# A change to a kernel

A Trainium2 kernel in raw Bass. Each change is traced through the code before it is run; then its result is given, and at the end why.

## The inputs

From the reference program:

~~~python
D_MODEL = 1024
BATCH = 1
SEQ = 128
DEPTH = 4
DEC_BATCH = 1
DEC_SEQ = 256
PAST_LEN = 128
GRID_W = 64
N_MIXERS = 3
N_ATTN_LAYERS = (DEPTH + 2) // 3
N_CONV_LAYERS = (DEPTH + 1) // 3
N_HGRN_LAYERS = DEPTH // 3
N_MOD = 9
N_NORMS = 6
D_FF = 2816
FFN_RES = 0.5
ATTN_HEADS = 16
ATTN_KV_HEADS = 4
ATTN_GROUPS = ATTN_HEADS // ATTN_KV_HEADS
HEAD_DIM = 64
ATTN_DIM = ATTN_HEADS * HEAD_DIM
WINDOW = 128
BLOCK = 128
ATTN_SCALE = HEAD_DIM ** -0.5
ROPE_BASE = 10000.0
ROPE_PAIRS_PER_AXIS = HEAD_DIM // 4
CONV_WIDTH = 3
HGRN_HEADS = 8
HGRN_DK = 128
HGRN_DV = D_MODEL // HGRN_HEADS
HGRN_FD = HGRN_HEADS * HGRN_DK
CHUNK = 16
EPS = 1e-6
kernel_name = 'hybrid_diffusion_prefix_trunk_step'
_drawn_inputs = setup_inputs
def setup_inputs(seed: int = 0) -> dict:
    key = jax.random.key(seed)
    ks = jax.random.split(key, 24)
    nrm = lambda k, shape, s: jax.random.normal(k, shape, jnp.float32) * s
    D = D_MODEL
    qkv_dim = ATTN_DIM + 2 * ATTN_KV_HEADS * HEAD_DIM
    return {
        'x_prompt': nrm(ks[0], (BATCH, SEQ, D), 1.0),
        'x_sample': nrm(ks[1], (DEC_BATCH, DEC_SEQ, D), 1.0),
        'cache_k': nrm(ks[2], (DEC_BATCH, N_ATTN_LAYERS, PAST_LEN, ATTN_KV_HEADS, HEAD_DIM), 1.0),
        'cache_v': nrm(ks[3], (DEC_BATCH, N_ATTN_LAYERS, PAST_LEN, ATTN_KV_HEADS, HEAD_DIM), 1.0),
        'state_hgrn': nrm(ks[4], (DEC_BATCH, N_HGRN_LAYERS, 2, HGRN_HEADS, HGRN_DK, HGRN_DV), 0.5),
        'c': nrm(ks[5], (DEC_BATCH, D), 1.0),
        'c_ctx': nrm(ks[6], (D,), 1.0),
        'w_ada': nrm(ks[7], (DEPTH, D, N_MOD * D), 0.5 * D ** -0.5),
        'b_ada': nrm(ks[8], (DEPTH, N_MOD * D), 0.01),
        'norm_g': 1.0 + nrm(ks[9], (DEPTH, N_NORMS, D), 0.05),
        'w_ffn_in': nrm(ks[10], (DEPTH, 2, D, 2 * D_FF), D ** -0.5),
        'w_ffn_out': nrm(ks[11], (DEPTH, 2, D_FF, D), D_FF ** -0.5),
        'w_attn_qkv': nrm(ks[12], (N_ATTN_LAYERS, D, qkv_dim), D ** -0.5),
        'w_attn_o': nrm(ks[13], (N_ATTN_LAYERS, ATTN_DIM, D), ATTN_DIM ** -0.5),
        'attn_sink': nrm(ks[14], (N_ATTN_LAYERS, ATTN_HEADS), 1.0),
        'w_conv_in': nrm(ks[15], (N_CONV_LAYERS, D, 3 * D), D ** -0.5),
        'conv_w': nrm(ks[16], (N_CONV_LAYERS, CONV_WIDTH, D), CONV_WIDTH ** -0.5),
        'conv_b': nrm(ks[17], (N_CONV_LAYERS, D), 0.01),
        'w_conv_out': nrm(ks[18], (N_CONV_LAYERS, D, D), D ** -0.5),
        'w_hgrn_in': nrm(ks[19], (N_HGRN_LAYERS, D, 3 * HGRN_FD + 2 * D), D ** -0.5),
        'hgrn_lb': nrm(ks[20], (2, DEPTH, HGRN_FD), 1.0),
        'hgrn_norm_g': 1.0 + nrm(ks[21], (N_HGRN_LAYERS, HGRN_DV), 0.05),
        'w_hgrn_out': nrm(ks[22], (N_HGRN_LAYERS, D, D), D ** -0.5),
    }
def setup_inputs(seed=0):
    import zlib
    import numpy as np
    out = dict(_drawn_inputs(seed))
    spreads = {}
    factors = {'state_hgrn': 8.0, 'attn_sink': 8.0, 'conv_b': 22.205, 'hgrn_norm_g': 17.066}
    for name, (base, spread) in spreads.items():
        noise = np.random.default_rng([zlib.crc32(name.encode()), seed]).standard_normal(out[name].shape)
        drawn = base * np.exp(spread * noise) if base else spread * noise
        out[name] = jnp.asarray(drawn.astype(out[name].dtype))
    for name, factor in factors.items():
        out[name] = (out[name] * factor).astype(out[name].dtype)
    return out
~~~

## The kernel

This version passes the check below. Parts that the changes do not touch are left out, as marked.

~~~python
from contextlib import ExitStack
import numpy as np
import concourse.bass as bass
from concourse import mybir
F32 = mybir.dt.float32
F32R = mybir.dt.float32r
I32 = mybir.dt.int32
ALU = mybir.AluOpType
ACT = mybir.ActivationFunctionType
AX_X = mybir.AxisListType.X
P = 128
D = 1024
DC = D // P
TP, TS = 128, 256
T = TP + TS
# ... lines 16 to 20 left out
HEADS, KVH, HD = 16, 4, 64
EPS = 1e-6
GROUPS = ((0, TP), (TP, T))
# ... lines 24 to 80 left out
def build(nc, ins, outs, n_sub=12):
# ... lines 82 to 103 left out
    QKV_CHUNKS = [DC, DC + 1, 0, DC + 2, DC + 3] + list(range(1, DC))
# ... lines 105 to 114 left out
    def mixer_blocks(s):
        if sub_kind[s] == "attn":
            w_in, w_out = W["w_attn_qkv"][s // 9], W["w_attn_o"][s // 9]
            mine = [Phase(s, "qkv", 3, lambda i, j: col_block(w_in, QKV_CHUNKS[4 * i + j] * P))]
        elif sub_kind[s] == "conv":
# ... lines 120 to 175 left out
    def mod_cols(u):
        return slice(u * DC, (u + 1) * DC)
# ... lines 178 to 247 left out
    psum = [psum_stack.enter_context(nc.psum_tensor(f"bank{n}", [P, 512], F32)) for n in range(8)]
    sem_stack = ExitStack()
    def sem(name):
        return sem_stack.enter_context(nc.semaphore(name))
    raw_landed = [sem(f"raw_landed{n}") for n in range(RAW)]
    w_hi_made, w_lo_made, block_done = sem("w_hi_made"), sem("w_lo_made"), sem("block_done")
    bank_free = [sem(f"bank_free{n}") for n in range(4)]
    a_read, b_read, h2_hi_made, h2_lo_made = sem("a_read"), sem("b_read"), sem("h2_hi_made"), sem("h2_lo_made")
    ada_landed = [sem(f"ada_landed{n}") for n in range(DC // 2)]
    ada_first_in = [sem(f"ada_first_in{n}") for n in range(2 * DC)]
    fold_made, sums_made = sem("fold_made"), sem("sums_made")
    ada_used, rows_copied, rows_made = sem("ada_used"), sem("rows_copied"), sem("rows_made")
    ada_turned, mods_made = sem("ada_turned"), sem("mods_made")
    s_ready, g_ready, cols_step = sem("s_ready"), sem("g_ready"), sem("cols_step")
    g_written, g_landed = sem("g_written"), sem("g_landed")
    acc_done, squares_made, og_made, o_var_made, o_r_made = (
        sem("acc_done"), sem("squares_made"), sem("og_made"), sem("o_var_made"), sem("o_r_made"))
    h_lo_last, y_made, y_var_made, y_r_made, hn_made, hn_turned = (
        sem("h_lo_last"), sem("y_made"), sem("y_var_made"), sem("y_r_made"), sem("hn_made"), sem("hn_turned"))
    hf_low, hf_high = sem("hf_low"), sem("hf_high")
    h_low_made, h_high_made, h_lo_made = sem("h_low_made"), sem("h_high_made"), sem("h_lo_made")
    consts_in, consts_set = sem("consts_in"), sem("consts_set")
    vec_in, x_in = sem("vec_in"), sem("x_in")
    turn_done, turn_copied_v, turn_copied_a = sem("turn_done"), sem("turn_copied_v"), sem("turn_copied_a")
    cond_made = sem("cond_made")
    out_stored = sem("out_stored")
    def stores_until(s):
        return 2 * sub_kind[:s].count("attn")
    def need(eng, signal, n):
        if n > 0:
            eng.wait_ge(signal, n)
# ... lines 279 to 285 left out
    mix_hi_made, o_lo_made = sem("mix_hi_made"), sem("o_lo_made")
# ... lines 287 to 292 left out
    SCALE = HD ** -0.5
# ... lines 294 to 296 left out
    vt = put("vt", [P, NT, KVH * HD])
    pt2 = put("pt2", [P, KEYS])
    kc = put("kc", [P, KVH, P])
    vc = put("vc", [P, KVH * HD])
# ... lines 301 to 304 left out
    kc_raw = put("kc_raw", [P, KVH, 2, HD])
# ... lines 306 to 312 left out
    k_new = put("k_new", [P, KVH * HD])
    soft = put("soft", [P, 2, 16])
    rope_tmp = put("rope_tmp", [P, 2, TS])
    rot_m = attn_k[:, 0:P]
    dup_m = [attn_k[:, P * (1 + g):P * (2 + g)] for g in range(2)]
    duprot_m = [attn_k[:, P * (3 + g):P * (4 + g)] for g in range(2)]
    cos_t = attn_k[:, 5 * P:5 * P + TS]
    sin_t = attn_k[:, 5 * P + TS:5 * P + 2 * TS]
# ... lines 321 to 326 stand in the diff
    prob_made, soft_step, p_normed, pt_done = sem("prob_made"), sem("soft_step"), sem("p_normed"), sem("pt_done")
    pt_copied_v, pt_copied_a, pv_done = sem("pt_copied_v"), sem("pt_copied_a"), sem("pv_done")
    qkv_taken = sem("qkv_taken")
    def attn_number(s):
        return s // 9
    put = pool_of(span)
    conv_z = put("conv_z", [P, DC, T])
    conv_r = put("conv_r", [P, DC, T])
    conv_step = sem("conv_step")
# ... lines 336 to 365 left out
    def level_cols(lv):
        return slice(NT * 32 * (1 + lv % 2), NT * 32 * (2 + lv % 2))
    def evacuated(eng, s, p):
        bank = hgrn_bank(p)
# ... lines 370 to 373 left out
    def per_slot(name):
        return [sem(f"{name}{z}") for z in range(2)]
    mask_in, lb_step, sig_made = sem("mask_in"), sem("lb_step"), sem("sig_made")
# ... lines 377 to 390 left out
    def sp_core_start(sp, s):
# ... lines 392 to 400 left out
        elif sub_kind[s] == "hgrn":
            sp_hgrn_start(sp, s)
    def sp_core(sp, s):
# ... lines 404 to 408 left out
        elif sub_kind[s] == "hgrn":
            sp_hgrn_core(sp, s)
    def pe_core(pe, s):
        for x in range(4):
            pe.wait_ge(bank_free[x], use_end[s][x] + 1)
    ROPE_ORDER = [("k", 0), ("k", 1), ("q", 0), ("k", 2), ("k", 3)] + [("q", j) for j in range(1, DC)]
    FIRST_ROPES = 5
    Q_AT = {j: ROPE_ORDER.index(("q", j)) for j in range(DC)}
    def qkv_bank(p):
# ... lines 418 to 423 stand in the diff
    def pe_attn(pe, s, first_two, in_block, out_part):
        mm = nc.tensor.matmul
        a, mi, b0 = attn_number(s), mixer_number(s), first_block[s]
        taken = len(QKV_CHUNKS) * a
        def turn_cache():
            pe.wait_ge(attn_in, 16 * 5 * (a + 1))
            for g in range(KVH):
# ... lines 431 to 433 left out
        def turn_values():
            pe.wait_ge(qkv_taken, taken + 5)
# ... lines 436 to 443 left out
        def dup(g):
            if g == 0:
                pe.wait_ge(qkv_taken, taken + 1)
            elif g == 1:
                pe.wait_ge(attn_turn_copied, 4 * a + 1)
            else:
                pe.wait_ge(qkv_taken, taken + 2)
                pe.wait_ge(k_dup_copied, KVH * a + g - 1)
            mm(psum[4 + (g + 1) % 2][:, 0:T], dup_m[g % 2], qkv[:, DC + g // 2, :], start=True,
# ... lines 453 to 461 stand in the diff
            stat, src = (duprot_m[i % 2], DC + i // 2) if kind == "k" else (rot_m, i)
            mm(psum[rope_bank(n)][:, 0:TS], stat, qkv[:, src, TP:T], start=True, stop=True).then_inc(rope_rot, 1)
        def scores(j):
            g = 2 * j // (HEADS // KVH)
            pe.wait_ge(rope_add, ROPE * a + Q_AT[j] + 1)
            pe.wait_ge(k_dup_copied, KVH * a + g + 1)
            if j == 0:
                pe.wait_ge(qkv_taken, taken + 5)
            else:
                pe.wait_ge(score_read, HEADS * a + 2 * j)
            halves = [slice(0, HD), slice(HD, P)]
            q = [[qkv[half, j, t * P:(t + 1) * P] for t in range(NT)] for half in halves]
            for x, half in enumerate(halves):
                mm(psum[2 * x][:, 0:TS], q[x][1], kd[half, g, TP:T], start=True, stop=True)
            for x, half in enumerate(halves):
                mm(psum[2 * x + 1][:, 0:TS], q[x][2], kd[half, g, TP:T], start=True, stop=True)
# ... lines 478 to 481 left out
            for x, half in enumerate(halves):
                mm(psum[2 * x][:, T:T + P], q[x][0], kd[half, g, 0:TP], start=True, stop=True).then_inc(score_done, 1)
# ... lines 484 to 495 left out
        def values(c):
# ... lines 497 to 499 left out
            if c == 0:
                pe.wait_ge(rope_sin, ROPE * a + FIRST_ROPES)
            else:
                pe.wait_ge(mix_hi_made, DC * mi + c)
            cols = slice(g * HD, (g + 1) * HD)
            key = [vt[:, 1, cols], vt[:, 2, cols], vc[:, cols]]
            for x in range(2):
                lo = HD * x
                mm(psum[6][lo:lo + HD, 0:P], vt[:, 0, cols], pt[(2 * c + x) % 3][:, 3 * P:4 * P], start=True,
                   stop=True, tile_position=(0, lo))
            for blk in range(2):
                for k in range(3):
                    kt = 4 * blk + k
                    for x in range(2):
                        lo = HD * x
                        last = mm(psum[6][lo:lo + HD, (1 + blk) * P:(2 + blk) * P], key[k],
# ... lines 516 to 522 left out
        pe.wait_ge(qkv_taken, taken + 1)
        rotate(0)
        rotate(1)
        in_block(b0 + 3, qkv_bank(3))
        dup(1)
        rotate(2)
        dup(2)
        rotate(3)
        pe.wait_ge(qkv_taken, taken + 1)
        in_block(b0 + 4, qkv_bank(4))
        dup(3)
# ... lines 534 to 546 stand in the diff
                turn_probs(2 * j - 1)
            scores(j + 1)
        turn_probs(HEADS - 4)
        values(DC - 3)
        turn_probs(HEADS - 3)
        pe.wait_ge(score_read, HEADS * (a + 1))
        out_part(0, range(2))
# ... lines 554 to 561 left out
    def act_attn(act, s, split):
        A = nc.scalar.activation
        a, mi, b0 = attn_number(s), mixer_number(s), first_block[s]
        def take(p):
            act.wait_ge(block_done, b0 + p + 1)
            A(qkv[:, QKV_CHUNKS[p], :], psum[qkv_bank(p)][:, 0:T], ACT.Copy).then_inc(qkv_taken, 1)
        def copy_cache():
            act.wait_ge(attn_turned, 3 * a + 1)
            A(kc[:, :, :].rearrange("p g s -> p (g s)"), psum[4][:, :], ACT.Copy).then_inc(attn_turn_copied, 1)
        def copy_values():
            act.wait_ge(attn_turned, 3 * a + 2)
            A(vt[:, 0:2, :].rearrange("p n d -> p (n d)"), psum[4][:, :], ACT.Copy).then_inc(attn_turn_copied, 1)
            act.wait_ge(attn_turned, 3 * a + 3)
            A(vt[:, 2, :], psum[5][:, 0:2 * P], ACT.Copy).then_inc(attn_turn_copied, 1)
            A(k_new[:, :], psum[5][:, 2 * P:4 * P], ACT.Copy).then_inc(attn_turn_copied, 1)
        def copy_key(g):
            act.wait_ge(k_dup_done, KVH * a + g + 1)
            A(kd[:, g, :], psum[4 + (g + 1) % 2][:, 0:T], ACT.Copy).then_inc(k_dup_copied, 1)
        def copy_probs(h):
            act.wait_ge(pt_done, HEADS * a + h + 1)
            if h >= 3:
                act.wait_ge(pv_done, DC * a + (h - 3) // 2 + 1)
# ... lines 584 to 589 stand in the diff
                act.wait_ge(pt_done, HEADS * a + h - 2)
            neg = soft[:, h % 2, 3:6]
            for g in range(3):
                seg = slice(SEG_AT[g], SEG_AT[g] + SEG[g])
                A(pr[h % 3][:, seg], sm[:, h % 2, seg], ACT.Exp, bias=neg[:, g:g + 1], scale=SCALE,
                  accum_out=soft[:, h % 2, 6 + g:7 + g])
            A(soft[:, h % 2, 9:12], neg, ACT.Exp, bias=sink[:, h:h + 1]).then_inc(prob_made, 1)
        def output(c):
            act.wait_ge(pv_done, DC * a + c + 1)
            act.wait_ge(o_lo_made, DC * mi + c - 1 + CREDIT)
            A(tmp[:, 2 + c % 2, :], psum[6][:, 0:T], ACT.Copy)
            A(o_hi[:, c, :], psum[6][:, 0:T], ACT.Copy).then_inc(mix_hi_made, 1)
# ... lines 602 to 609 left out
        take(3)
        copy_key(1)
        copy_key(2)
        split(b0 + 9)
        take(4)
        copy_key(3)
        split(b0 + 10)
# ... lines 617 to 622 stand in the diff
                copy_probs(2 * j - 2)
            probs(2 * j + 1)
            if j >= 2:
                output(j - 2)
            if j >= 1:
                copy_probs(2 * j - 1)
            split(b0 + 11 + j)
# ... lines 630 to 632 left out
        copy_probs(HEADS - 3)
        probs(HEADS - 1)
        copy_probs(HEADS - 2)
        output(DC - 2)
        copy_probs(HEADS - 1)
        output(DC - 1)
    def dve_attn(dve, s, split):
# ... lines 640 to 650 stand in the diff
            if h >= 2:
                dve.wait_ge(prob_made, n - 1)
            x = h % 2
            for g in range(3):
                seg = slice(SEG_AT[g], SEG_AT[g] + SEG[g])
                src = psum[2 * x][:, seg] if g < 2 else psum[2 * x + 1][:, 0:T]
                last = V.tensor_tensor_reduce(sm[:, x, seg], src, band_t[:, seg], 1.0, sink8[:, h:h + 1],
# ... lines 658 to 660 left out
            V.tensor_scalar(soft[:, x, 3:6], soft[:, x, 0:3], -SCALE, None, ALU.mult).then_inc(neg_made, 1)
# ... lines 662 to 666 left out
        def normalize(h):
# ... lines 668 to 673 left out
            for g in range(3):
                seg = slice(SEG_AT[g], SEG_AT[g] + SEG[g])
                last = V.tensor_scalar(pr[h % 3][:, seg], pr[h % 3][:, seg], soft[:, x, 12 + g:13 + g], None, ALU.mult)
# ... lines 677 to 679 left out
        rope(0)
        rope(1)
        split(b0 + 8)
        rope(2)
        rope(3)
        split(b0 + 9)
        rope(4)
        dve.wait_ge(sink8_made, a + 1)
        for j in range(DC - 1):
# ... lines 689 to 696 stand in the diff
        maxima(HEADS - 2)
        maxima(HEADS - 1)
        copy_probs(HEADS - 3)
        normalize(HEADS - 2)
        split(b0 + 17)
        normalize(HEADS - 1)
        copy_probs(HEADS - 1)
        dve.wait_ge(out_stored, 16 * stores_until(s + 1))
    def gp_attn(gp, s):
        G = nc.gpsimd
# ... lines 707 to 716 stand in the diff
                            ALU.subtract).then_inc(o_lo_made, 1)
        gp.wait_ge(attn_in, 16 * 5 * (a + 1))
        G.tensor_scalar(sink8[:, :], sink[:, :], 1.0 / SCALE, None, ALU.mult).then_inc(sink8_made, 1)
        for n in range(FIRST_ROPES):
            cosine(n)
# ... lines 722 to 727 stand in the diff
        A = nc.scalar.activation
        ja, jb = 2 * half, 2 * half + 1
        block = ph.block0 + 4 * i
        if ph.kind == "conv_z":
            act.wait_ge(block_done, block + ja + 1)
            act.wait_ge(bank_free[jb], ph.use0[jb] + i + 1)
            A(tmp[:, half, :], psum[ja][:, 0:T], ACT.Copy).then_inc(bank_free[ja], 1)
    def dve_mix(dve, ph, i, half):
        V = nc.vector
        ja, jb = 2 * half, 2 * half + 1
        block = ph.block0 + 4 * i
        if ph.kind == "conv_z":
            c = 2 * i + half
            dve.wait_ge(bank_free[ja], ph.use0[ja] + i + 2)
            dve.wait_ge(block_done, block + jb + 1)
            V.tensor_tensor(conv_z[:, c, :], psum[jb][:, 0:T], tmp[:, half, :], ALU.mult).then_inc(bank_free[jb], 1)
# ... lines 744 to 747 left out
            V.tensor_scalar(r, z, tap(1), misc[:, bass.ds(CB + c, 1)], ALU.mult, ALU.add).then_inc(conv_step, 1)
            n = 5 * c + 1
            for q, (j, (lo, hi)) in enumerate([(0, g) for g in GROUPS] + [(2, g) for g in GROUPS]):
                dve.wait_ge(conv_step, n + (0 if q == 0 else q - 1))
                dst, src = (slice(lo + 1, hi), slice(lo, hi - 1)) if j == 0 else (slice(lo, hi - 1), slice(lo + 1, hi))
                V.scalar_tensor_tensor(out=conv_r[:, c, dst], in0=conv_z[:, c, src], scalar=tap(j),
                                       in1=conv_r[:, c, dst], op0=ALU.mult, op1=ALU.add).then_inc(conv_step, 1)
        elif ph.kind == "conv_g":
            for j in (ja, jb):
                c = 4 * i + j
                dve.wait_ge(block_done, block + j + 1)
# ... lines 759 to 761 left out
                V.tensor_tensor(tmp[:, j, :], psum[j][:, 0:T], conv_r[:, c, :], ALU.mult).then_inc(bank_free[j], 1)
                dve.wait_ge(bank_free[j], ph.use0[j] + i + 2)
                V.tensor_copy(o_hi[:, c, :], tmp[:, j, :]).then_inc(mix_hi_made, 1)
    def gp_mix(gp, ph, i):
        G = nc.gpsimd
        if ph.kind == "conv_g":
            for j in range(4):
                c = 4 * i + j
                gp.wait_ge(mix_hi_made, DC * mixer_number(ph.s) + c + 1)
                G.tensor_tensor(o_lo[:, c, :], tmp[:, j, :], o_hi[:, c, :].bitcast(F32),
                                ALU.subtract).then_inc(o_lo_made, 1)
    def gp_core(gp, s):
        if sub_kind[s] == "hgrn":
            gp_hgrn_core(gp, s)
        elif sub_kind[s] == "attn":
            gp_attn(gp, s)
# ... lines 778 to 788 left out
    def sp_hgrn_start(sp, s):
        sp.wait_ge(block_done, phases[s][0].block0 + 1)
# ... lines 791 to 793 left out
    def sp_hgrn_state_in(sp, i):
        for z in range(2):
            need(sp, o_done[z], i)
# ... lines 797 to 810 left out
    def pe_hgrn(pe, s, first_two, in_block, out_part):
        mm = nc.tensor.matmul
        ph = phases[s][0]
        def diagonal(z, i):
            pe.wait_ge(k_init[z], 2 * i + 2)
            pe.wait_ge(q_step[z], Q_STEPS * i + 2)
            need(pe, x_copied[z], i)
            for t in range(NT):
                for g in range(4):
                    rows = slice(t * P + 32 * g, t * P + 32 * g + 32)
# ... lines 821 to 824 left out
        def turn_v(z, i):
            evacuated(pe, s, SLOTS * i + 6 + z)
            need(pe, st_copied[z], i)
# ... lines 828 to 831 left out
        def level(z, i, lv):
# ... lines 833 to 837 left out
            if lv < LOW:
# ... lines 839 to 841 left out
                need(pe, merged[z], LOW * i + lv)
# ... lines 843 to 851 left out
            need(pe, o_step[z], i)
# ... lines 853 to 906 left out
        def step(i, k):
# ... lines 908 to 910 left out
            for z in range(2):
                if k < LEVELS:
                    level(z, i, k)
                elif k == LEVELS:
                    across(z, i)
                elif k == LEVELS + 1:
                    end_state(z, i)
            for z in range(2):
                if k == 0 and i > 0:
                    norm_sums(z, i - 1)
                elif k == 2 and i > 0:
                    norm_spread(z, i - 1)
                elif k == 3:
                    turn_v(z, i)
                elif k == LEVELS + 1:
# ... lines 926 to 946 left out
        for c in range(DC - TAIL):
            out_part(c, (1, 2))
            for z in range(2):
                if c == 0:
                    norm_sums(z, last_pair)
                elif c == 1:
                    norm_spread(z, last_pair)
    def act_lower_bound(act):
        A = nc.scalar.activation
        act.wait_ge(lb_step, 2)
        A(lb_exp[:, :, :, :], lb_exp[:, :, :, :], ACT.Exp).then_inc(lb_step, 1)
    def act_hgrn(act, s, split):
        A = nc.scalar.activation
# ... lines 960 to 962 left out
        def evacuate(p):
            kind, h = hgrn_block(p)
            bank = hgrn_bank(p)
            act.wait_ge(block_done, ph.block0 + p + 1)
            if kind == "v":
                A(hg_v[:, h, :], psum[bank][:, 0:T], ACT.Copy).then_inc(bank_free[bank], 1)
# ... lines 969 to 972 left out
        def keys(z, i):
            need(act, kr_turned[z], i)
            for d in range(DIRS):
                evacuated(act, s, SLOTS * i + 2 + 2 * d + z)
                A(hg_kr[z][:, d, :], hg_f[d][:, 2 * i + z, :], ACT.Identity, bias=ones[:, 0:1],
                  scale=-1.0).then_inc(k_init[z], 1)
        def weave(z, i, lv):
            if lv == 0:
                act.wait_ge(k_init[z], 2 * i + 2)
                need(act, scr_done[z], SCORE_STEPS * (i - 1) + 1 + LOW if i > 0 else 0)
# ... lines 983 to 985 left out
            A(hg_m[z][:, :], woven(hg_kr[z], 0, T, 1 << lv), ACT.Copy).then_inc(woven_made[z], 1)
        def diagonal(z, i):
            act.wait_ge(scr_done[z], SCORE_STEPS * i + 1)
            need(act, s_copied[z], 5 * i)
            A(hg_low[z][:, :, :].rearrange("p t q -> p (t q)"), psum[SCORE + z][:, 0:NT * 32],
              ACT.Copy).then_inc(diag_copied[z], 1)
        def values(z, i):
            act.wait_ge(v_turned[z], i + 1)
            A(hg_v[:, 2 * i + z, :], psum[BYTOKEN + z][:, 0:T], ACT.Copy).then_inc(vt_copied[z], 1)
        def scores(z, i):
            sc = hg_q[:, 2 * i + z, :]
            act.wait_ge(scr_done[z], SCORE_STEPS * i + 1 + LEVELS)
            A(sc, psum[OUT + z][:, 0:T], ACT.Copy).then_inc(s_copied[z], 1)
            act.wait_ge(merged[z], LOW * (i + 1))
            act.wait_ge(s_copied[z], 5 * i + 1)
            for g in range(4):
                rows = slice(32 * g, 32 * g + 32)
                A(sc[rows, :].rearrange("p (t q) -> p t q", t=NT)[:, :, rows], hg_low[z][rows, :, :],
                  ACT.Copy).then_inc(s_copied[z], 1)
        def far(z, i):
            act.wait_ge(kr_turned[z], i + 1)
            A(hg_f[1][:, 2 * i + z, 0:2 * P], psum[BYTOKEN + z][:, 0:2 * P], ACT.Copy).then_inc(kt_copied[z], 1)
            A(hg_f[0][:, 2 * i + z, 0:2 * P], psum[SCORE + z][:, 0:2 * P], ACT.Copy).then_inc(x_copied[z], 1)
        def end_state(z, i):
            act.wait_ge(st_done[z], i + 1)
            need(act, state_stored[z], 16 * i)
            A(hg_out[z][:, :, :].rearrange("p d v -> p (d v)"), psum[BYTOKEN + z][:, 0:2 * P],
              ACT.Copy).then_inc(st_copied[z], 1)
# ... lines 1014 to 1016 left out
        def high_part(z, i):
            act.wait_ge(o_step[z], i + 1)
            A(o_hi[:, 2 * i + z, :], tmp[:, 2 + z, :], ACT.Copy).then_inc(mix_hi_made, 1)
        def step(i, k):
            for z in range(2):
                if k == 0:
                    diagonal(z, i)
                elif k == 3:
                    values(z, i)
                elif k == LEVELS - 1:
                    scores(z, i)
                elif k == LEVELS:
                    far(z, i)
                elif k == LEVELS + 1:
                    end_state(z, i)
                elif k == LEVELS + 2 and i + 1 < PAIRS:
                    keys(z, i + 1)
                    weave(z, i + 1, 0)
            for z in range(2):
                if k == LEVELS + 1 and i >= 0:
                    squares(z, i)
                elif k == 3 and i > 0:
# ... lines 1039 to 1055 left out
    def dve_lower_bound(dve):
        V = nc.vector
# ... lines 1058 to 1063 left out
        V.tensor_tensor(lb_exp[:, :, :, :], row, cols(MAX).unsqueeze(2).to_broadcast([P, DIRS, DEPTH, HG]),
                        ALU.subtract).then_inc(lb_step, 1)
# ... lines 1066 to 1072 left out
        V.tensor_tensor(hg_lb[:, LOWER, :], hg_lb[:, TOP, :], hg_lb[:, SUM, :], ALU.mult).then_inc(lb_step, 1)
        dve.wait_ge(lb_step, 7)
        V.tensor_scalar(hg_lb[:, REST, :], hg_lb[:, LOWER, :], -1.0, 1.0, ALU.mult, ALU.add).then_inc(lb_step, 1)
    def dve_hgrn(dve, s, split):
        V = nc.vector
        mi = mixer_number(s)
        ph = phases[s][0]
        def evacuate(p):
# ... lines 1081 to 1085 left out
            if kind in ("ff", "fb"):
                d = 0 if kind == "ff" else 1
                V.tensor_scalar(hg_f[d][:, h, :], sig, hg_lb[:, 4, bass.ds(d * HG + h, 1)],
                                hg_lb[:, 3, bass.ds(d * HG + h, 1)], ALU.mult, ALU.add).then_inc(freed, 1)
            elif kind == "q":
                V.scalar_tensor_tensor(out=hg_q[:, h, :], in0=bank, scalar=P ** -0.5, in1=sig,
                                       op0=ALU.mult, op1=ALU.mult).then_inc(freed, 1)
            else:
                V.tensor_tensor(hg_g[:, h, :], bank, sig, ALU.mult).then_inc(freed, 1)
        def queries(z, i):
            need(dve, o_done[z], i)
            evacuated(dve, s, SLOTS * i + 4 + z)
            for d in range(DIRS):
                V.tensor_tensor(query(z, d), hg_q[:, 2 * i + z, :], hg_f[d][:, 2 * i + z, :],
                                ALU.mult).then_inc(q_step[z], 1)
        def level(z, i, lv):
# ... lines 1102 to 1106 left out
            for d in range(DIRS):
                part = halves(query(z, d), 1 << lv)[:, :, 1 - d]
                V.tensor_tensor(part, part, decay(z, d, h, lv, d), ALU.mult).then_inc(q_step[z], 1)
        def merge(z, i, lv):
            if lv == 0:
                dve.wait_ge(diag_copied[z], i + 1)
            need(dve, merged[z], LOW * i + lv)
# ... lines 1114 to 1116 left out
        def far(z, i):
# ... lines 1118 to 1120 left out
            for d in range(DIRS):
                part = query(z, d)[:, (2 - d) * P:(3 - d) * P]
                at = DECAYS[LEVELS - 1] + 1 + d
                V.tensor_scalar(part, part, hg_t[z][:, d, at:at + 1], None, ALU.mult).then_inc(q_step[z], 1)
        def gate(z, i):
# ... lines 1126 to 1129 left out
            V.scalar_tensor_tensor(out=tmp[:, 2 + z, :], in0=psum[OUT + z][:, 0:T], scalar=misc[:, NG:NG + 1],
                                   in1=hg_g[:, h, :], op0=ALU.mult, op1=ALU.mult).then_inc(o_gated[z], 1)
        def norm_variance(z, i):
            dve.wait_ge(o_var[z], i + 1)
            V.tensor_scalar(hg_r[z][:, 0:NT], psum[OUT + z][:, T:T + NT], 1.0 / P, EPS, ALU.mult,
                            ALU.add).then_inc(var_read[z], 1)
        def norm_diagonal(z, i):
            dve.wait_ge(root_made[z], i + 1)
            V.tensor_tensor(hg_v[:, 2 * i + z, :].rearrange("p (t q) -> p t q", t=NT),
                            ident.unsqueeze(1).to_broadcast([P, NT, P]),
                            hg_r[z][:, 4:4 + NT].unsqueeze(2).to_broadcast([P, NT, P]),
                            ALU.mult).then_inc(o_dg_made[z], 1)
        def norm_output(z, i):
            dve.wait_ge(o_spread[z], i + 1)
            dve.wait_ge(o_gated[z], i + 1)
            V.tensor_tensor(tmp[:, 2 + z, :], psum[OUT + z][:, 0:T], tmp[:, 2 + z, :], ALU.mult).then_inc(o_step[z], 1)
        def step(i, k):
# ... lines 1147 to 1149 left out
            for z in range(2):
                if k == 1 and i > 0:
                    norm_diagonal(z, i - 1)
                elif k == LEVELS:
                    far(z, i)
                elif k == LEVELS + 2 and i + 1 < PAIRS:
# ... lines 1156 to 1159 left out
            for z in range(2):
# ... lines 1161 to 1164 left out
                elif k == 2 and i > 0:
# ... lines 1166 to 1183 left out
    def gp_hgrn_core(gp, s):
        G = nc.gpsimd
        mi = mixer_number(s)
        gp.wait_ge(mods_made, units_end[s])
        def decays(z, i, lv):
            h = 2 * i + z
            if lv == 0:
                need(gp, q_step[z], Q_STEPS * i)
                gp.wait_ge(scr_done[z], SCORE_STEPS * i + 1)
                for d in range(DIRS):
                    f = hg_f[d][:, h, :].rearrange("p (n two) -> p n two", two=2)
                    G.tensor_tensor(hg_t[z][:, d, 0:DECAYS[1]], f[:, :, 0], f[:, :, 1],
                                    ALU.mult).then_inc(t_step[z], 1)
            else:
                gp.wait_ge(t_step[z], T_STEPS * i + 1 + lv)
                t = hg_t[z][:, :, DECAYS[lv - 1]:DECAYS[lv]].rearrange("p d (n two) -> p d n two", two=2)
                G.tensor_tensor(hg_t[z][:, :, DECAYS[lv]:DECAYS[lv + 1]], t[:, :, :, 0], t[:, :, :, 1],
                                ALU.mult).then_inc(t_step[z], 1)
        def level(z, i, lv):
            h = 2 * i + z
            if lv < LOW:
                gp.wait_ge(scr_done[z], SCORE_STEPS * i + 1)
                gp.wait_ge(woven_made[z], LOW * i + lv + 1)
            else:
                gp.wait_ge(scr_done[z], SCORE_STEPS * i + 2 + lv)
            need(gp, k_step[z], K_STEPS * i + 2 * lv)
            if lv > 0:
                gp.wait_ge(t_step[z], T_STEPS * i + 1 + lv)
            for d in range(DIRS):
                part = halves(hg_kr[z][:, d, :], 1 << lv)[:, :, d]
                G.tensor_tensor(part, part, decay(z, d, h, lv, 1 - d), ALU.mult).then_inc(k_step[z], 1)
        def norm_root(z, i):
            gp.wait_ge(var_read[z], i + 1)
            G.tensor_tensor(hg_r[z][:, 4:4 + NT], hg_r[z][:, 0:NT], m_half, ALU.pow).then_inc(root_made[z], 1)
        def low_part(z, i):
            h = 2 * i + z
            gp.wait_ge(mix_hi_made, DC * mi + h + 1)
            G.tensor_tensor(o_lo[:, h, :], tmp[:, 2 + z, :], o_hi[:, h, :].bitcast(F32),
                            ALU.subtract).then_inc(o_lo_made, 1)
        for i in range(PAIRS):
            for lv in range(LEVELS):
# ... lines 1225 to 1228 left out
                for z in range(2):
                    if lv == 0 and i > 0:
                        norm_root(z, i - 1)
                    elif lv == 3 and i > 0:
# ... lines 1233 to 1240 left out
    def tokens(t):
        return slice(t * P, (t + 1) * P)
# ... lines 1243 to 1247 left out
    def columns(n):
        return slice(n * D // 2, (n + 1) * D // 2)
# ... lines 1250 to 1252 left out
    def _(sp):
        def load_block(b):
            need(sp, w_lo_made, b - RAW + 1)
# ... lines 1256 to 1271 left out
        def read_gains(s):
            sp.wait_ge(g_written, 16 * (s + 1))
            need(sp, og_made, 2 * NT * s)
            src = g_dram[s:s + 1].rearrange("s g c p -> s (g c p)").to_broadcast([P, 2 * D])
            sp.dma_start(g_rows[:, :, :].rearrange("p g d -> p (g d)"), src).then_inc(g_landed, 16)
        def sub_layer(s):
# ... lines 1278 to 1283 left out
            for b in range(n_blocks(s)):
# ... lines 1285 to 1293 left out
                elif b == (3 if sub_kind[s] == "attn" else 12):
                    sp_core_start(sp, s)
                elif sub_kind[s] == "hgrn" and b % SLOTS == 4 and b > 2 * SLOTS:
# ... lines 1297 to 1337 left out
    def _(pe):
        mm = nc.tensor.matmul
        def in_block(b, bank):
# ... lines 1341 to 1348 left out
            last.then_inc(block_done, 1)
        def first_blocks(s, banks):
            b0, n = first_block[s], 2 * NT * (s + 1)
            for pair in range(DC // 2):
                pe.wait_ge(h_low_made if pair < 2 else h_high_made, n - 1 + pair % 2)
                rest = slice(P, T)
# ... lines 1355 to 1361 left out
            for half in (1, 0):
                pe.wait_ge(h_lo_made, (NT - 1) * (2 * (s + 1) - half))
                pe.wait_ge(h_lo_last, 2 * (s + 1) - half)
                for j, bank in enumerate(banks):
# ... lines 1366 to 1368 left out
                    if half == 0:
                        last.then_inc(block_done, 1)
# ... lines 1371 to 1395 left out
        def out_block(s, c, b, tiles=range(NT)):
# ... lines 1397 to 1402 left out
            if t == NT - 1:
                last.then_inc(block_done, 1)
# ... lines 1405 to 1411 left out
        def out_tail(s, chunks, b):
# ... lines 1413 to 1415 left out
            for t in range(NT):
                for n, i in late_last if t == 0 else order:
# ... lines 1418 to 1422 left out
                    if t == NT - 1 and n == 1:
                        last.then_inc(block_done, 1)
                    elif i == TAIL - 1:
# ... lines 1426 to 1428 left out
            if e < N_SUB:
                turn_normed(e, 1)
                if sub_kind[s] == "ffn":
                    pe.wait_ge(a_read, FC * (ffn_number(s) + 1))
                    pe.wait_ge(b_read, FC * (ffn_number(s) + 1))
                    need(pe, mods_made, units_end[s])
# ... lines 1435 to 1446 left out
        def fold_columns(u, bank):
            pe.wait_ge(sums_made, sum_number[u])
            need(pe, mods_made, u)
# ... lines 1450 to 1485 left out
        def mixer(s):
# ... lines 1487 to 1499 left out
            for p in range(n_in):
                if p == 1:
                    first_blocks(s, (0, 1))
                elif p > 1:
# ... lines 1504 to 1524 left out
        for half in range(4):
            if half % 2 == 1:
                pe.wait_ge(rows_copied, half // 2 + 1)
            elif half > 0:
# ... lines 1529 to 1533 left out
            if half % 2 == 1:
                need(pe, mods_made, half // 2)
# ... lines 1536 to 1544 left out
    def _(act):
        A = nc.scalar.activation
        def split(b):
# ... lines 1548 to 1550 left out
            need(act, block_done, b - RING + 1)
            A(w_hi[:, b % RING, :], raw[:, b % RAW, :], ACT.Copy).then_inc(w_hi_made, 1)
        def ada_copy(half, bank):
# ... lines 1554 to 1556 left out
            A(ada_rows[:, :], psum[bank][:, 0:ADA_COLS], ACT.Copy).then_inc(rows_copied, 1)
        def ffn(s):
            b0, n0 = first_block[s], FC * ffn_number(s)
            split_to = 6
            for f in range(FC):
# ... lines 1562 to 1564 left out
                act.wait_ge(block_done, b0 + at_a(f) + 1)
# ... lines 1566 to 1589 left out
        def out_squares(e, t, n):
# ... lines 1591 to 1593 left out
            else:
                act.wait_ge(block_done, first_block[e])
# ... lines 1596 to 1659 left out
        def turn_copy(n, dst, src):
            act.wait_ge(turn_done, n + 1)
            A(dst, src, ACT.Copy).then_inc(turn_copied_a, 1)
# ... lines 1663 to 1681 left out
    def _(dve):
        V = nc.vector
        def split(b):
# ... lines 1685 to 1687 left out
            V.tensor_tensor(w_lo[:, b % RING, :], raw[:, b % RAW, :], w_hi[:, b % RING, :].bitcast(F32),
                            ALU.subtract).then_inc(w_lo_made, 1)
# ... lines 1690 to 1694 left out
        def fold_slab(u, k):
# ... lines 1696 to 1699 left out
            for g in range(2):
                slab, c, acc = ada_raw[:, n % (DC // 2), :], cond[:, k, g:g + 1], fold[:, g, :]
                if k == 0:
                    V.tensor_scalar(acc, slab, c, None, ALU.mult).then_inc(fold_made, 1)
# ... lines 1704 to 1712 left out
        def mod_add(u, bank, at=0):
# ... lines 1714 to 1717 left out
        def ffn(s):
# ... lines 1719 to 1721 left out
            for f in range(FC):
# ... lines 1723 to 1727 left out
                dve.wait_ge(block_done, b0 + at_b(f) + 1)
                need(dve, h2_lo_made, n0 + f - 1)
                V.tensor_tensor(tmp[:, 2 + f % 2, :], psum[7][:, 0:T], tmp[:, f % 2, :], ALU.mult).then_inc(b_read, 1)
                dve.wait_ge(b_read, n0 + f + 1)
                if f >= H2:
                    dve.wait_ge(block_done, b0 + at_o(f - H2) + 1)
# ... lines 1734 to 1762 left out
        def gated(e, t, n):
# ... lines 1764 to 1766 left out
            V.tensor_tensor(og[:, t % 2, columns(n)], psum[2 * t + n][:, :], g_rows[:, group_of(t), columns(n)],
                            ALU.mult).then_inc(og_made, 1)
# ... lines 1769 to 1781 left out
        def normed(e, t):
# ... lines 1783 to 1785 left out
            for n in range(2):
                V.tensor_scalar(hn[:, t % 2, columns(n)], y[:, t, columns(n)], y_r[:, t:t + 1], None,
                                ALU.mult).then_inc(hn_made, 1)
# ... lines 1789 to 1803 left out
        def lo_last(e, half):
# ... lines 1805 to 1807 left out
            V.tensor_tensor(h_lo[:, ks, tokens(t)], hf[:, t, ks, :], h_hi[:, ks, tokens(t)].bitcast(F32),
                            ALU.subtract).then_inc(h_lo_last, 1)
# ... lines 1810 to 1883 left out
    def _(gp):
        G = nc.gpsimd
        cols_n = [0]
        def scale_gains(s):
            gp.wait_ge(mods_made, 3 * s + 2)
# ... lines 1889 to 1892 left out
            G.tensor_tensor(s_cols[:, :, :], mod[:, mod_cols(3 * s + 1), :], g, ALU.mult).then_inc(cols_step, 1)
            gp.wait_ge(cols_step, n)
            G.tensor_tensor(s_cols[:, :, :], s_cols[:, :, :], g, ALU.add).then_inc(s_ready, 1)
        def out_gains(s):
            gp.wait_ge(mods_made, 3 * s + 3)
# ... lines 1898 to 1900 left out
            if s % 3 == 1:
                G.tensor_tensor(g_out[:, :, :], m, g, ALU.mult).then_inc(g_ready, 1)
                return
            n = cols_n[0] = cols_n[0] + 1
            G.tensor_tensor(g_out[:, :, :], m, g, ALU.mult).then_inc(cols_step, 1)
            gp.wait_ge(cols_step, n)
            G.tensor_scalar(g_out[:, :, :], g_out[:, :, :], 0.5, None, ALU.mult).then_inc(g_ready, 1)
# ... lines 1908 to 1911 left out
        def out_root(e, t):
            gp.wait_ge(o_var_made, NT * (e - 1) + t + 1)
            G.tensor_tensor(o_r[:, t:t + 1], o_var_t[:, t:t + 1], m_half[:, 0:1], ALU.pow).then_inc(o_r_made, 1)
        def y_root(e, t):
            gp.wait_ge(y_var_made, NT * e + t + 1)
            G.tensor_tensor(y_r[:, t:t + 1], y_var_t[:, t:t + 1], m_half[:, 0:1], ALU.pow).then_inc(y_r_made, 1)
        def lo_half(e, t, half):
            gp.wait_ge(h_high_made if half else h_low_made, 2 * (NT * e + t) + 2)
            ks = slice(4 * half, 4 * half + 4)
            G.tensor_tensor(h_lo[:, ks, tokens(t)], hf[:, t, ks, :], h_hi[:, ks, tokens(t)].bitcast(F32),
                            ALU.subtract).then_inc(h_lo_made, 1)
        def boundary(e):
# ... lines 1924 to 1930 left out
            elif e < N_SUB:
# ... lines 1932 to 1934 left out
                gp.wait_ge(h_high_made, 2 * (NT * e + NT - 2) + 2)
# ... lines 1936 to 1941 left out
        def ffn(s):
            n0 = FC * ffn_number(s)
            for f in range(FC):
                if f == FC - TAIL:
                    gains(s)
                gp.wait_ge(h2_hi_made, n0 + f + 1)
                G.tensor_tensor(h2_lo[:, f % H2, :], tmp[:, 2 + f % 2, :], h2_hi[:, f % H2, :].bitcast(F32),
                                ALU.subtract).then_inc(h2_lo_made, 1)
# ... lines 1950 to 1962 left out
        gp.sem_inc(o_lo_made, CREDIT)
        gp.wait_ge(turn_copied_a, 2)
        gp.wait_ge(turn_copied_v, 3)
        gp.wait_ge(consts_set, 2)
# ... lines 1967 to 1993 left out
~~~

## The check

Each version is built for the chip and then run in the instruction-level simulator with its race detector on. The run must end, and the outputs must be finite and agree with the reference within bounds. A version can fail by a data race, a semaphore race, a deadlock, NaN or inf, wrong values, a read of memory that it has not written, or a refusal by the build. The simulator fills memory that was never written with NaN and refuses most reads of bytes that still belong to an earlier tile.

## Change 1, to the kernel above

~~~diff
--- before.py
+++ after.py
@@ -321,6 +321,7 @@
     band_t = attn_k[:, 5 * P + 2 * TS:]
     ROPE = KVH + DC
     attn_in, attn_turned, attn_turn_copied = sem("attn_in"), sem("attn_turned"), sem("attn_turn_copied")
+    rope_swapped, rope_low = sem("rope_swapped"), sem("rope_low")
     rope_rot, k_dup_done, k_dup_copied = sem("rope_rot"), sem("k_dup_done"), sem("k_dup_copied")
     rope_cos, rope_sin, rope_add = sem("rope_cos"), sem("rope_sin"), sem("rope_add")
     sink8_made, score_done, score_read, neg_made = sem("sink8_made"), sem("score_done"), sem("score_read"), sem("neg_made")
@@ -418,6 +419,9 @@
         return p if p < 4 else 0 if p == 4 else 7
     def rope_bank(n):
         return 6 + n % 2 if n < FIRST_ROPES else 7
+    SWAPS = len(ROPE_ORDER) - FIRST_ROPES
+    def quarter(q):
+        return slice(32 * q, 32 * q + 32)
     def rope_dst(n):
         kind, i = ROPE_ORDER[n]
         return kd[:, i, TP:T] if kind == "k" else qkv[:, i, TP:T]
@@ -453,9 +457,7 @@
                stop=True).then_inc(k_dup_done, 1)
         def rotate(n):
             kind, i = ROPE_ORDER[n]
-            if n >= FIRST_ROPES:
-                pe.wait_ge(qkv_taken, taken + n + 1)
-            elif n >= 2:
+            if n >= 2:
                 pe.wait_ge(rope_sin, ROPE * a + n - 1)
                 if kind == "q":
                     pe.wait_ge(qkv_taken, taken + 3)
@@ -534,13 +536,16 @@
         rotate(4)
         scores(0)
         for j in range(DC - 1):
-            pe.wait_ge(rope_sin, ROPE * a + FIRST_ROPES + j - (1 if j == 0 else 0))
+            if j == 0:
+                pe.wait_ge(rope_sin, ROPE * a + FIRST_ROPES - 1)
+            else:
+                pe.wait_ge(rope_sin, ROPE * a + FIRST_ROPES + j)
+                pe.wait_ge(rope_swapped, SWAPS * a + j)
             in_block(b0 + FIRST_ROPES + j, 7)
             if j == 0:
                 turn_values()
             else:
                 turn_probs(2 * j - 2)
-            rotate(FIRST_ROPES + j)
             if j >= 2:
                 values(j - 2)
             if j >= 1:
@@ -584,6 +589,11 @@
             A(pt[h % 3][:, 0:512], psum[4][:, :], ACT.Copy).then_inc(pt_copied_a, 1)
             if h % 2 == 0:
                 A(pt[h % 3][:, 512:KEYS], psum[5][:, 0:KEYS - 512], ACT.Copy).then_inc(pt_copied_v, 1)
+        def swap(n):
+            need(act, rope_add, ROPE * a + n - 1)
+            for q in range(2, 4):
+                last = A(rope_tmp[quarter(q), n % 2, :], psum[7][quarter(q ^ 1), TP:T], ACT.Copy, scale=-1.0)
+            last.then_inc(rope_swapped, 1)
         def probs(h):
             act.wait_ge(neg_made, HEADS * a + h + 1)
             if h >= 3:
@@ -617,6 +627,7 @@
         for j in range(DC - 1):
             probs(2 * j)
             take(FIRST_ROPES + j)
+            swap(FIRST_ROPES + j)
             if j == 0:
                 copy_values()
             else:
@@ -640,11 +651,22 @@
         V = nc.vector
         a, b0 = attn_number(s), first_block[s]
         def rope(n):
-            dve.wait_ge(rope_rot, ROPE * a + n + 1)
+            dve.wait_ge(rope_rot, FIRST_ROPES * a + n + 1)
             V.tensor_tensor(rope_tmp[:, n % 2, :], psum[rope_bank(n)][:, 0:TS], sin_t, ALU.mult).then_inc(rope_sin, 1)
             dve.wait_ge(rope_cos, ROPE * a + n + 1)
             dve.wait_ge(rope_sin, ROPE * a + n + 1)
             V.tensor_tensor(rope_dst(n), rope_dst(n), rope_tmp[:, n % 2, :], ALU.add).then_inc(rope_add, 1)
+        def turned(n):
+            dve.wait_ge(block_done, b0 + n + 1)
+            for q in range(2):
+                last = V.tensor_tensor(rope_tmp[quarter(q), n % 2, :], psum[7][quarter(q ^ 1), TP:T],
+                                       sin_t[quarter(q ^ 1), :], ALU.mult)
+            last.then_inc(rope_sin, 1)
+        def rope_end(n):
+            dve.wait_ge(rope_cos, ROPE * a + n + 1)
+            dve.wait_ge(rope_sin, ROPE * a + n + 1)
+            dve.wait_ge(rope_low, SWAPS * a + n - FIRST_ROPES + 1)
+            V.tensor_tensor(rope_dst(n), rope_dst(n), rope_tmp[:, n % 2, :], ALU.subtract).then_inc(rope_add, 1)
         def maxima(h):
             n = HEADS * a + h
             dve.wait_ge(score_done, n + 1)
@@ -689,8 +711,9 @@
             maxima(2 * j)
             maxima(2 * j + 1)
             normalize(2 * j)
-            rope(FIRST_ROPES + j)
+            turned(FIRST_ROPES + j)
             split(b0 + 10 + j)
+            rope_end(FIRST_ROPES + j)
             if j >= 1:
                 copy_probs(2 * j - 1)
             normalize(2 * j + 1)
@@ -707,10 +730,17 @@
         a, mi = attn_number(s), mixer_number(s)
         def cosine(n):
             kind, i = ROPE_ORDER[n]
-            gp.wait_ge(rope_rot, ROPE * a + n + 1)
+            if n < FIRST_ROPES:
+                gp.wait_ge(rope_rot, FIRST_ROPES * a + n + 1)
+            else:
+                gp.wait_ge(qkv_taken, len(QKV_CHUNKS) * a + n + 1)
             if kind == "k":
                 gp.wait_ge(k_dup_copied, KVH * a + i + 1)
             G.tensor_tensor(rope_dst(n), rope_dst(n), cos_t, ALU.mult).then_inc(rope_cos, 1)
+        def sine_low(n):
+            gp.wait_ge(rope_swapped, SWAPS * a + n - FIRST_ROPES + 1)
+            low = rope_tmp[HD:P, n % 2, :]
+            G.tensor_tensor(low, low, sin_t[HD:P, :], ALU.mult).then_inc(rope_low, 1)
         def low_part(c):
             gp.wait_ge(mix_hi_made, DC * mi + c + 1)
             G.tensor_tensor(o_lo[:, c, :], tmp[:, 2 + c % 2, :], o_hi[:, c, :].bitcast(F32),
@@ -722,6 +752,7 @@
         for j in range(DC + 2):
             if j < DC - 1:
                 cosine(FIRST_ROPES + j)
+                sine_low(FIRST_ROPES + j)
             if j >= 2:
                 low_part(j - 2)
     def act_mix(act, ph, i, half):
~~~

### Trace

**Step 1. The diff, hunk by hunk.**
- Two semaphores are added, `rope_swapped` and `rope_low`.
- `SWAPS = 12 - 5 = 7`, and `quarter(q)` gives a 32-partition slice.
- `rotate`: the `n >= FIRST_ROPES` branch goes, with its wait `qkv_taken >= taken + n + 1`.
- PE loop: the guard of bank 7 before `in_block` changes, and `rotate(5+j)` goes.
- ACT `swap(n)`: bank 7 partitions 64..127, columns 128..383, negated and crossed into `rope_tmp[64:128, n%2]`. It is called after `take`.
- DVE: `rope` counts `rope_rot` from `FIRST_ROPES * a`. `turned` reads bank 7 partitions 0..63, and `rope_end` subtracts.
- DVE loop: `turned`, `split`, `rope_end`.
- GpSimd: `cosine` waits on `rope_rot` or `qkv_taken`. `sine_low` multiplies `rope_tmp[64:128]` by `sin_t[64:128]`, and is called after each late `cosine`.

**Step 2. Counts.** The remaining rotates are 0..4, so `rope_rot` rises 5 per attention layer, which matches `FIRST_ROPES * a + n + 1` in `rope` and in `cosine`. `rope_sin` rises 5 from `rope` plus 7 from `turned`, giving 12 = `ROPE` (4 + 8). `rope_add` rises 12 likewise. `rope_swapped` and `rope_low` rise 7 each. `qkv_taken` rises 12 per layer, the length of `QKV_CHUNKS`. With a = 1, n = 5: `rope_swapped >= 8` and `rope_low >= 8`, the first values of that layer. Each count comes from one engine, so no foreign increment can satisfy a wait.

**Step 3. Right chunk and right columns?** n = 5 is `("q", 1)`, and `QKV_CHUNKS[5]` is 1. n = 11 is `("q", 7)` and chunk 7. `qkv_bank(5..11)` is 7. Columns `TP:T` are 256 wide, as in `rope_tmp` and `sin_t`.

**Step 4. Signs.** Is the subtraction right? Let the sine table be s0 on quarter 0 and s1 on quarter 1. The old form added rot(x)*sin. The new low half gives out0 = x0 cos - x1 s1 and out1 = x1 cos - x0 s0. In the high half `scale=-1.0` gives out2 = x2 cos + x3 s2 and out3 = x3 cos + x2 s3. These agree between heads exactly if the sine table changes sign between quarters (s0 = -s1), with `rot_m` a plain swap. The tables' construction is left out. The use of `sin_t[quarter(q ^ 1)]` with a subtraction fits a signed table, and nothing printed contradicts it.

**Step 5. Operands.** DVE has one PSUM input and one SBUF input, both starting at the same quarter, with output in another quarter. Starts are 0, 32, 64 and 96. GpSimd touches SBUF only, partitions 64..127. `ACT.Copy` with an immediate scale computes func(scale*x). No illegal operand is visible.

**Step 6. Slots of `rope_tmp`.** `swap(5)` writes slot 1, last read by `rope(3)`'s add. It waits for `rope_add >= 12a + 4`, which is that add. `swap(8)` waits for 12a + 7, i.e. n = 6's `rope_end`, and `swap(11)` for 12a + 10, n = 9's. DVE's write in `turned(n)` follows the add of n - 2, the same WAR that `rope` has, and DVE has by then waited for work behind that add: for `rope_sin` in `rope(4)` when n = 5, and for `score_done` in `maxima`, through PE's wait on `rope_add`, for later n. `rope_end(n)` waits for `rope_sin`, `rope_low` and `rope_cos`. `rope_low` carries GpSimd's write and, behind it, ACT's. Every half of the slot is written before the read.

**Step 7. Bank 7 rewritten too early?** For j = 0 the wait is `rope_sin >= 12a + 4`, so `rope(3)`, the last reader of bank 7, is done. For j = 3 the waits are 12a + 8 (`turned(7)`) and `rope_swapped >= 7a + 3` (`swap(7)`). `take(7)` precedes `swap(7)` on ACT, so it is covered too. After j = 6, `scores(7)` needs `rope_add >= 12a + 12`, which stands behind `turned(11)` and `swap(11)`. These PE writes are ordered after all readers.

**Step 8. The removed wait.** `rotate` held PE until `take(n)`. `scores(j)` also reads the prompt columns of `qkv` written by `take`. Its wait on `rope_add` leads through `rope_cos` to `cosine`, which now waits for `qkv_taken >= 12a + n + 1`. The ordering survives for PE.

**Step 9. Cycle?** Middle trip j = 3: ACT runs `probs(6)`, `take(8)`, `swap(8)`. `probs(6)` needs the maximum of head 6 and `pt_done` of head 3, from the previous trip. DVE's `rope_end(8)` needs `sine_low(8)`, thus `swap(8)`, which needs `rope_end(6)`, two trips back. GpSimd's `low_part(1)` needs `output(1)`, after `probs(7)`, whose maximum DVE makes before `turned(8)`. DVE's `split(b0+13)` pairs with ACT's split of trip 2. `copy_probs(5)` stands after `rope_end(8)`, but nothing `rope_end(8)` needs requires it. At the first trip `swap(5)` needs only `rope(3)`; at the last, `rope_end(9)`. No loop.

**Step 10. Two readers of bank 7.** Who orders DVE's read against ACT's? `turned(n)` waits only for `block_done >= b0 + n + 1`. `take(n)` waits for that same value and reads `psum[7][:, 0:T]`, all four quadrants. `turned(n)` reads `psum[7]` partitions 32..63, then 0..31. Does an earlier DVE wait cover `take`? `normalize(2j)` stands behind at most `probs(2j)`, which precedes `take(5+j)` on ACT. `maxima(2j+1)` waits on PE's scores and at most an older `prob_made`. Nothing printed carries `qkv_taken` for n to DVE before `turned(n)`. The wait on `rope_cos`, which would carry it, comes in `rope_end`, after the read.

In the old form DVE read bank 7 only after `rotate`, which waited for `qkv_taken`. The Trainium skill's PSUM page says that two engines on one bank and quadrant at once raise `PSUM_COLLISION`, reads against reads included, and that the colliding readers get wrong data. Both engines are released by the same `block_done` increment, so overlap is natural at n = 5 already, whenever both are waiting for the block.

**Step 11. `swap` against `turned`.** ACT reads quadrants 2 and 3 there, DVE quadrants 1 and 0. Different quadrants of one bank may be accessed together. That pair closes; the `take` pair does not.

**Step 12. Weighing.** Slots, counts, bank rewrite and liveness all close. The sign rests on an unseen table but is self-consistent. What remains is the unordered ACT and DVE access to bank 7, quadrants 0 and 1, from the first late rope on. It involves reads only, so whether the race detector reports it is the main uncertainty. The forecast is a PSUM bank conflict between `take(5)` and `turned(5)`.

Verdict before the run: it fails with a data race (chance of passing: 36 in 100).

### Result

The version failed with a data race.

~~~text
PsumBankConflict: PSUM bank conflict (core 0): Activation READ(bank7) and the earlier DVE READ(bank7) both use PSUM bank 7, partitions 0-31, and nothing orders them: the earlier instruction is DVE instruction #330 and engine Activation is only synchronized with DVE instructions through #316.
Prior Instruction I-26610 : DVE TensorTensor out=[dt.float32@rope_tmp_111_set+16640:[[512, 32], [1, 256]]] in=[dt.float32@bank7_set+128:[[512, 32], [1, 256]], dt.float32@attn_k_101_set+896:[[2048, 32], [1, 256]]] op=AluOpType.mult  update:S[rope_sin]++1
Current Instruction I-21995 : ACT Activation wait:S[block_done]>=72 out=[dt.float32@qkv_95_set+384:[[4608, 128], [1, 384]]] in=[dt.float32@bank7_set:[[512, 128], [1, 384]], 0, 1, 0] func=ActivationFunctionType.Copy  update:S[qkv_taken]++1
~~~

## Trying a fix

Step 10 found this pair: I-26610 is the second multiply of `turned(n)`, reading bank 7 partitions 0-31, and I-21995 is `take(n)`, waiting only for `block_done` 72. The new `turned` needs `take`'s increment of `qkv_taken` before its first read.

~~~diff
--- before.py
+++ after.py
@@ -658,5 +658,5 @@
             V.tensor_tensor(rope_dst(n), rope_dst(n), rope_tmp[:, n % 2, :], ALU.add).then_inc(rope_add, 1)
         def turned(n):
-            dve.wait_ge(block_done, b0 + n + 1)
+            dve.wait_ge(qkv_taken, len(QKV_CHUNKS) * a + n + 1)
             for q in range(2):
                 last = V.tensor_tensor(rope_tmp[quarter(q), n % 2, :], psum[7][quarter(q ^ 1), TP:T],
~~~

`take(n)` itself waits for the block, so `qkv_taken` at `12a + n + 1` orders `turned(n)` behind both PE's write and ACT's read. `swap(n)` keeps to partitions 64..127. No loop arises: before `take(5 + j)` ACT needs only `probs(2j)` and older work, whose maximum DVE makes earlier. Only ACT raises `qkv_taken`, so the count is safe. The unseen sine table's signs remain the main risk, and the run stopped before testing them. Chance of passing: 85 in 100.

The patched version failed with a data race.

~~~text
RaceCondition: Serialization hazard (Pool instruction with Q7 core 4 reading SBUF partitions 64-79 then Pool instruction with Q7 core 0 reading SBUF partitions 64-79): the earlier instruction is Pool instruction #58 and engine Pool is only synchronized with Pool instructions through #57 when the current instruction issues; two Q7 cores both reading, or both writing, the same 16 SBUF partitions at the same time can corrupt data and hang the Pool engine (seen on trn2 hardware). Make the Pool engine wait for the earlier instruction's completion before it issues the current one.
Earlier instruction:
I-32401 :  PL TensorTensor wait:S[qkv_taken]>=6 out=[dt.float32@qkv_95_set+512:[[4608, 128], [1, 256]]] in=[dt.float32@qkv_95_set+512:[[4608, 128], [1, 256]], dt.float32@attn_k_101_set+640:[[2048, 128], [1, 256]]] op=AluOpType.mult  update:S[rope_cos]++1
Current instruction:
[cut]
~~~

### A second try, on top of the first

The run got past the bank conflict of the first try; another fault that it hid now shows. The current instruction is cut, but the earlier one, Pool #58 waiting for `qkv_taken` 6, is `cosine(5)` over 128 partitions, so core 4 has 64-79. `sine_low(5)` follows, added by the change. Its operands start at `HD`, partition 64, so core 0 has 64-79. Its `rope_swapped` wait says nothing of `cosine(5)`, and Pool is synchronized only through #57. The reverse slip stands behind it: `cosine(n + 1)` or `low_part(j - 2)` starts at partition 0 with no wait for `sine_low(n)`. A repair must let Pool wait on both sides; inside `sine_low`, two waits cover every trip.

~~~diff
--- before.py
+++ after.py
@@ -739,7 +739,9 @@
             G.tensor_tensor(rope_dst(n), rope_dst(n), cos_t, ALU.mult).then_inc(rope_cos, 1)
         def sine_low(n):
+            gp.wait_ge(rope_cos, ROPE * a + n + 1)
             gp.wait_ge(rope_swapped, SWAPS * a + n - FIRST_ROPES + 1)
             low = rope_tmp[HD:P, n % 2, :]
             G.tensor_tensor(low, low, sin_t[HD:P, :], ALU.mult).then_inc(rope_low, 1)
+            gp.wait_ge(rope_low, SWAPS * a + n - FIRST_ROPES + 1)
         def low_part(c):
             gp.wait_ge(mix_hi_made, DC * mi + c + 1)
~~~

The wait on `rope_cos` orders `sine_low(n)` behind `cosine(n)` and all older Pool work, and the wait on `rope_low` orders all later Pool work behind `sine_low(n)`. Both counts are raised by Pool alone, with 12 and 7 per layer, and each counted instruction is already issued, so neither wait can close a loop. What remains is the sign of the unseen sine table, which neither run has confirmed, and any fault not yet reached. Chance of passing: 85 in 100.

The patched version passed the check.

The pass confirms both orders for the check, and the sine signs; the patched version was not run on a chip. The two patches together cure both faults, and the last gives up the overlap of `sine_low(n)` with the Pool instructions before and after it. "`cosine(n + 1)` or `low_part(j - 2)`" is half false: `cosine(n + 1)` already followed through `neg_made`, since `rope_end(n)` waits for `rope_low`. Only `low_part(j - 2)` was open. No run tested either wait in `sine_low` alone.

## Why change 1 failed

The first rule stands in the message and in the Trainium skill's page "PSUM — Partial Sum Buffer": two engines on one bank and quadrant at once collide, reads against reads included. There a chip raises `PSUM_COLLISION` and colliding readers mostly get wrong data, so a chip would be harmed whenever the reads overlap; not run. Before the change, DVE read bank 7 for a late rope (n of 5 or more) only after `rope_rot`, from a `rotate(n)` that had waited for `qkv_taken`.

The second rule concerns Pool. Its Q7 cores are counted from the start partition of the operand, and issue order alone does not keep one core behind another. Instructions with different start partitions can therefore put two cores on the same 16 partitions, a hazard that is real on trn2. Before the change, the printed Pool instructions of `gp_attn` all started at partition 0, so each core kept its own partitions. `sine_low` was the first to start at 64. `low_part(j - 2)` behind it waits for `output(j - 2)`, which does not depend on `sine_low(5 + j)`.

The trace in hindsight. The forecast was right. Step 10 decided it, and step 8 holds: the ordering given by the removed wait survives for PE. Step 4 rested on sine tables that are left out; the patched version keeps the same arithmetic and passes, which settles the sign for the check. Steps 9 and 10 rested partly on left-out lines of `normalize`; the message confirms that no wait there orders the two reads. The doubt in step 12, whether two reads are reported, is settled: they are. Step 11 holds too: the patched version leaves `swap(n)` and `turned(n)` unordered and passes. The trace missed the Pool hazard. Step 5 noted that GpSimd touches partitions 64..127 but did not ask which core serves them, against the instruction before and the one after.

To carry over. When a change removes an instruction that stood between two engines' reads of one PSUM bank, list the waits that went with it and check each reader pair per bank and quadrant, read against read included. A shared wait on the producer does not order its consumers. When a Pool instruction starts at another partition than its neighbours, and two cores can so meet on the same 16 partitions, check that Pool waits for completion on each side where they can.
